# A change to a kernel

A Trainium2 kernel in Tile. Each change is traced through the code before it is run; then its result is given, and at the end why.

## The reference

~~~python
import numpy as np
def setup_inputs():
    return {
        "x": np.random.randn(8192, 8192).astype(np.float32),
    }
def reference(x: np.ndarray) -> np.ndarray:
    return np.var(x, axis=1)
import numpy as _np_drawn
_drawn = setup_inputs
def setup_inputs():
    _np_drawn.random.seed(267945924)
    return _drawn()
~~~

## The kernel

This version passes the check below.

~~~python
from contextlib import ExitStack
import concourse.bass as bass
import concourse.tile as tile
from concourse import mybir
from concourse.masks import make_identity
from concourse._compat import with_exitstack
FP32 = mybir.dt.float32
ACTF = mybir.ActivationFunctionType
ALU = mybir.AluOpType
class Counted:
    def __init__(self, engine, sem):
        self.engine, self.sem, self.n = engine, sem, 0
    def mark(self, ins):
        ins.then_inc(self.sem, 1)
        self.n += 1
        return (self.sem, self.n)
@with_exitstack
def kernel_body(
    ctx: ExitStack,
    tc: tile.TileContext,
    x: bass.AP,
    out: bass.AP,
):
    nc = tc.nc
    P = 128
    n, m = x.shape
    F = nc.vector.BN_STATS_FMAX
    J = 2
    NT = n // (P * J)
    H = m // 2
    SLOTS = 3
    NA = 5120
    x_t = x.rearrange("(t p j) f -> t p (j f)", p=P, j=J)
    out_tj = out.rearrange("(t q) -> t q", q=P * J)
    x_r = x.rearrange("(r p) f -> r p f", p=P)
    out_r = out.rearrange("(r p) -> r p", p=P)
    def sbuf(name, shape):
        return nc.alloc_sbuf_tensor(name, shape, FP32).ap()
    slots = [sbuf(f"slot{i}", [P, J * m]) for i in range(SLOTS)]
    ssq = sbuf("ssq", [P, J, NT])
    means = sbuf("means", [P, J * (SLOTS + 1)])
    mv = [sbuf(f"mv{j}", [P, 33]) for j in range(J)]
    vl = [sbuf(f"vl{j}", [P, P]) for j in range(J)]
    parts = sbuf("parts", [P, 2])
    tmp = sbuf("tmp", [P, 9])
    ident = sbuf("ident", [P, P])
    vs = sbuf("vs", [NT - 1, P, J])
    tail = [2048, 2048, 1024] + [F] * 5 + [F // 2] * 2
    nb = len(tail) - 3
    st = [sbuf("st0", [P, m // F * 6]), sbuf("st1", [P, nb * 6 + 3])]
    pair = nc.alloc_psum_tensor("pair", [P, H], FP32).ap()
    half = sbuf("half", [P, H // 2])
    vp = pair[0 : NT - 1, H - F : H - F + J * P].rearrange("t (j p) -> t j p", j=J)
    stored = nc.alloc_semaphore("stored")
    sem = tc.alloc_semaphore
    V, A, G, T = (Counted(e, sem(f"done_{s}")) for e, s in
                  ((nc.vector, "v"), (nc.scalar, "a"), (nc.gpsimd, "g"), (nc.tensor, "t")))
    landed = [sem(f"landed{i}") for i in range(SLOTS)]
    averaged, gathered = sem("averaged"), sem("gathered")
    sp = nc.sync
    def wait(engine, *marks):
        for s, v in marks:
            engine.wait_ge(s, v)
    def row_sum(acc, src, scale, *marks, junk=None, mark=True):
        wait(nc.vector, *marks)
        w = src.shape[1]
        junk = pair if junk is None else junk
        ins = nc.vector.tensor_tensor_reduce(
            out=junk[:, 0 : w // 2], in0=src[:, 0 : w // 2], in1=src[:, w // 2 : w],
            scale=scale, scalar=0.0, op0=ALU.add, op1=ALU.add, accum_out=acc)
        return V.mark(ins) if mark else ins
    def row_sq(mean, src, acc, *marks):
        wait(nc.scalar, *marks)
        return A.mark(nc.scalar.activation(out=src, in_=src, func=ACTF.Square, bias=mean, scale=-1.0, accum_out=acc))
    def piece(dst, src, *marks):
        wait(sp, *marks)
        s = sem(f"piece{len(pieces)}")
        sp.dma_start(out=dst, in_=src).then_inc(s, 16)
        pieces.append((s, 16))
        return pieces[-1]
    pieces = []
    def rows_of(t):
        return [slots[t % SLOTS][:, j * m : (j + 1) * m] for j in range(J)]
    with tc.tile_critical(no_gpsimd_drain=True):
        wait(nc.gpsimd, G.mark(nc.gpsimd.memset(ident, 0.0)))
        make_identity(nc, ident, nomemset=True)
        nc.gpsimd.memset(st[1][:, nb * 6 : nb * 6 + 1], float(NA))
        for j in range(J):
            nc.gpsimd.memset(mv[j], 0.0)
        nc.gpsimd.memset(ssq[:, :, NT - 1 : NT], 0.0)
        ready = G.mark(nc.gpsimd.memset(tmp, 0.0))
        early = []
        free = [(A.sem, J * (t + 1)) for t in range(NT - 1)]
        for t in range(NT - 2):
            if t >= SLOTS:
                wait(sp, free[t - SLOTS])
            load = sp.dma_start(out=slots[t % SLOTS], in_=x_t[t]).then_inc(landed[t % SLOTS], 16)
            if t < SLOTS:
                early.append(load.ins.name)
        v, a = nc.vector, nc.scalar
        rounds = (NT - 2) // SLOTS
        with v.Fori(0, rounds):
            for s in range(SLOTS):
                for j, row in enumerate(rows_of(s)):
                    c = s * J + j
                    got = [(landed[s], 16)] if j == 0 else []
                    row_sum(means[:, c : c + 1], row, 1.0 / m, *got, mark=False).then_inc(averaged, 1)
                    done = v.drain()
                    if j == 0:
                        done.then_inc(landed[s], -16)
        wait(a, ready)
        a.activation(out=tmp[:, 0:1], in_=ssq[:, 0, NT - 1 : NT], func=ACTF.Square)
        with a.Fori(0, rounds) as i:
            for s in range(SLOTS):
                for j, row in enumerate(rows_of(s)):
                    c = s * J + j
                    a.wait_ge(averaged, 1).then_inc(averaged, -1)
                    a.activation(out=row, in_=row, func=ACTF.Square, bias=means[:, c : c + 1], scale=-1.0,
                                 accum_out=ssq[:, j, bass.ds(i * SLOTS + s, 1)]).then_inc(A.sem, 1)
        A.n = J * (NT - 2)
        t = NT - 2
        whole, rows, c = slots[t % SLOTS], rows_of(t), J * SLOTS
        got = [piece(whole[:, lo:hi], x_t[t, :, lo:hi], *([free[t - SLOTS]] if lo == 0 else []))
               for lo, hi in ((0, m), (m, m + H), (m + H, 2 * m))]
        ok = row_sum(means[:, c : c + 1], rows[0], 1.0 / m, got[0])
        row_sq(means[:, c : c + 1], rows[0], ssq[:, 0, t : t + 1], ok)
        row_sum(parts[:, 0:1], rows[1][:, 0:H], 1.0 / m, got[1], junk=half[:, 0:2048])
        ok = row_sum(parts[:, 1:2], rows[1][:, H:m], 1.0 / m, got[2], ok, junk=pair[:, H // 2 :])
        summed = ok
        wait(a, ok)
        ok = A.mark(a.activation(out=means[:, c + 1 : c + 2], in_=parts[:, 0:1], func=ACTF.Identity,
                                 bias=parts[:, 1:2]))
        all_sq = row_sq(means[:, c + 1 : c + 2], rows[1], ssq[:, 1, t : t + 1], ok)
        r = J * (NT - 1)
        rows = rows_of(NT - 1)
        got = []
        for j, widths in enumerate(([2048] * 4, tail)):
            lo = 0
            for w in widths:
                got.append(((lo, w), piece(rows[j][:, lo : lo + w], x_r[r + j, :, lo : lo + w],
                                           *([free[NT - 1 - SLOTS]] if not got else []))))
                lo += w
        first, second = got[:4], got[4:]
        def bn(j, i, lo, w, *marks):
            wait(nc.vector, *marks)
            return V.mark(nc.vector.bn_stats(out=st[j][:, i * 6 : i * 6 + 6], in_=rows[j][:, lo : lo + w]))
        def variances(j, *marks):
            wait(v, *marks)
            ok = V.mark(v.bn_aggr(out=mv[j][:, 0:2], in_=st[j]))
            wait(v, ok)
            return V.mark(v.transpose(vl[j][:, 0:32], mv[j][:, 1:33]))
        def store(dst, src, *marks):
            wait(sp, *marks)
            return sp.dma_start(out=dst, in_=src).then_inc(stored, 16)
        for i in range(m // F):
            ok = bn(0, i, i * F, F, *([first[i // 4][1]] if i % 4 == 0 else [summed] if i == 1 else [ready] if i == 2 else []))
        k, s2, s3, m_a, d, e, q1, q2, q3 = [tmp[:, i : i + 1] for i in range(9)]
        parts1 = [(rows[1][:, lo : lo + w], ok) for (lo, w), ok in second[:3]]
        ok_k = row_sum(k, parts1[0][0], 1.0 / 2048, parts1[0][1], junk=pair[:, 0:1024])
        sq1 = row_sq(k, parts1[0][0], q1, ok_k)
        lines0 = variances(0, ok)
        wait(nc.tensor, ready, all_sq)
        for j in range(J):
            t_ok = T.mark(nc.tensor.transpose(vp[:, j], ssq[:, j, 0 : NT - 1], ident))
        wait(v, t_ok)
        vs_ok = V.mark(v.tensor_scalar(out=vs.rearrange("t p j -> t j p"), in0=vp, scalar1=1.0 / m, scalar2=None,
                                       op0=ALU.mult))
        ok2 = row_sum(s2, parts1[1][0], 1.0 / NA, parts1[1][1], junk=pair[:, 1024:2048])
        sq2 = row_sq(k, parts1[1][0], q2, ok2)
        ok3 = row_sum(s3, parts1[2][0], 1.0 / NA, parts1[2][1], junk=half)
        sq3 = row_sq(k, parts1[2][0], q3, ok3)
        g = nc.gpsimd
        b = nb * 6
        def small(ins, *marks):
            return G.mark(ins)
        wait(g, ok2)
        ok = small(g.tensor_scalar(out=m_a, in0=k, scalar1=2048.0 / NA, scalar2=0.0, op0=ALU.mult, op1=ALU.add))
        wait(g, ok)
        ok = small(g.tensor_tensor(out=m_a, in0=m_a, in1=s2, op=ALU.add))
        wait(g, ok, ok3)
        ok = small(g.tensor_tensor(out=st[1][:, b + 1 : b + 2], in0=m_a, in1=s3, op=ALU.add))
        wait(g, ok)
        ok = small(g.tensor_tensor(out=d, in0=st[1][:, b + 1 : b + 2], in1=k, op=ALU.subtract))
        wait(g, ok)
        ok = small(g.tensor_tensor(out=e, in0=d, in1=d, op=ALU.mult))
        wait(g, ok)
        ok = small(g.tensor_scalar(out=e, in0=e, scalar1=float(NA), scalar2=0.0, op0=ALU.mult, op1=ALU.add))
        wait(g, ok, sq1)
        ok = small(g.tensor_tensor(out=q1, in0=q1, in1=e, op=ALU.subtract))
        wait(g, ok)
        wait(g, sq2)
        ok = small(g.tensor_tensor(out=q2, in0=q2, in1=q1, op=ALU.add))
        wait(g, ok, sq3)
        g_ok = small(g.tensor_tensor(out=st[1][:, b + 2 : b + 3], in0=q3, in1=q2, op=ALU.add))
        for i, ((lo, w), ok) in enumerate(second[3:]):
            ok = bn(1, i, lo, w, ok, *([g_ok] if i == nb - 1 else []))
        ok = variances(1, ok)
        for b, (eng, copy) in enumerate(((v, v.tensor_copy), (a, a.copy), (g, g.tensor_copy)), 1):
            wait(eng, ok)
            copy(out=vl[1][0:1, b * 32 : b * 32 + 32], in_=vl[1][b * 32 : b * 32 + 1, 0:32]).then_inc(gathered, 1)
        store(out_r[r].rearrange("(b k) -> b k", k=32), vl[0][0::32, 0:32], lines0)
        store(out_tj[0:16], vs[0:16], vs_ok)
        store(out_tj[16 : NT - 1], vs[16 : NT - 1])
        last = store(out_r[r + 1 : r + 2], vl[1][0:1, :], (gathered, 3)).ins.name
    tc.close()
    tc.compile()
    blocks = nc.main_func.blocks
    nc.gpsimd.wait_ge(stored, 64).then_inc(stored, -64)
    inner = next(blk for blk in blocks if any(ins.name == last for ins in blk.instructions))
    leave = next(blk for blk in blocks if "after_critical" in blk.name)
    said = [ins for ins in leave.instructions if ins.engine == sp.engine][:2]
    leave.instructions = [ins for ins in leave.instructions if ins not in said]
    at = [ins.name for ins in inner.instructions].index(last) - 1
    inner.instructions = inner.instructions[:at] + said + inner.instructions[at:]
    loads = []
    for blk in blocks:
        for i in reversed(range(len(blk.instructions))):
            if blk.instructions[i].name in early:
                loads.insert(0, blk.instructions.pop(i))
    entry = blocks[0].instructions
    at = next(i for i, ins in enumerate(entry)
              if ins.engine == sp.engine and isinstance(ins, mybir.InstDrain))
    for i, ins in enumerate(loads):
        entry.insert(at + i, ins)
_INS = ['x']
_OUTS = [((8192,), 'float32')]
def kernel(**inputs):
    import numpy as _np
    import concourse.bacc as _bacc
    import concourse.tile as _tile
    from concourse import mybir as _mybir
    from concourse.bass_utils import run_bass_kernel_spmd as _run
    nc = _bacc.Bacc("TRN2", target_bir_lowering=False, num_devices=1)
    arrays, args = {}, []
    for name in _INS:
        a = _np.ascontiguousarray(inputs[name])
        if a.dtype.kind in "iu":
            a = a.astype(_np.int64)
        arrays[f"in_{name}_dram"] = a
        args.append(nc.dram_tensor(f"in_{name}_dram", a.shape, _mybir.dt.from_np(a.dtype), kind="ExternalInput").ap())
    for i, (shape, dtype) in enumerate(_OUTS):
        dt = _mybir.dt.from_np(_np.dtype(dtype))
        args.append(nc.dram_tensor(f"out_{i}_dram", shape, dt, kind="ExternalOutput").ap())
    with _tile.TileContext(nc) as tc:
        kernel_body(tc, *args)
    r = _run(nc, [arrays], core_ids=[0])
    got = tuple(r.results[0][f"out_{i}_dram"] for i in range(len(_OUTS)))
    return got[0]
~~~

## The check

Each version is built for the chip and then run in the instruction-level simulator with its race detector on. The run must end, and the outputs must be finite and agree with the reference within bounds. A version can fail by a data race, a semaphore race, a deadlock, NaN or inf, wrong values, a read of memory that it has not written, or a refusal by the build. The simulator fills memory that was never written with NaN and refuses most reads of bytes that still belong to an earlier tile. Tile gives a tile its slot at its first write; tiles of one tag take their slots in the order in which the code first writes them, while other ready work may be reordered; a deadlock over slots is found when the kernel is built.

## Change 1, to the kernel above

~~~diff
--- before.py
+++ after.py
@@ -5,6 +5,7 @@
 from concourse.masks import make_identity
 from concourse._compat import with_exitstack
 FP32 = mybir.dt.float32
+BF16 = mybir.dt.bfloat16
 ACTF = mybir.ActivationFunctionType
 ALU = mybir.AluOpType
 class Counted:
@@ -29,28 +30,30 @@
     NT = n // (P * J)
     H = m // 2
     SLOTS = 3
-    NA = 5120
+    K = 1024
     x_t = x.rearrange("(t p j) f -> t p (j f)", p=P, j=J)
     out_tj = out.rearrange("(t q) -> t q", q=P * J)
     x_r = x.rearrange("(r p) f -> r p f", p=P)
     out_r = out.rearrange("(r p) -> r p", p=P)
     def sbuf(name, shape):
         return nc.alloc_sbuf_tensor(name, shape, FP32).ap()
-    slots = [sbuf(f"slot{i}", [P, J * m]) for i in range(SLOTS)]
-    ssq = sbuf("ssq", [P, J, NT])
-    means = sbuf("means", [P, J * (SLOTS + 1)])
-    mv = [sbuf(f"mv{j}", [P, 33]) for j in range(J)]
-    vl = [sbuf(f"vl{j}", [P, P]) for j in range(J)]
-    parts = sbuf("parts", [P, 2])
-    tmp = sbuf("tmp", [P, 9])
+    rows_all = sbuf("rows", [P, SLOTS * J * m])
+    slots = [rows_all[:, i * J * m : (i + 1) * J * m] for i in range(SLOTS)]
+    ssq = sbuf("ssq", [P, J * NT])
+    means = sbuf("means", [P, J * SLOTS])
+    mv, vl = sbuf("mv", [P, 33]), sbuf("vl", [P, P])
+    tmp = sbuf("tmp", [P, 32])
     ident = sbuf("ident", [P, P])
-    vs = sbuf("vs", [NT - 1, P, J])
-    tail = [2048, 2048, 1024] + [F] * 5 + [F // 2] * 2
-    nb = len(tail) - 3
-    st = [sbuf("st0", [P, m // F * 6]), sbuf("st1", [P, nb * 6 + 3])]
-    pair = nc.alloc_psum_tensor("pair", [P, H], FP32).ap()
-    half = sbuf("half", [P, H // 2])
-    vp = pair[0 : NT - 1, H - F : H - F + J * P].rearrange("t (j p) -> t j p", j=J)
+    vs, line = sbuf("vs", [NT - 1, P, J]), sbuf("line", [1, P])
+    tail = [("B", 3 * F), ("A", 2048), ("B", 3 * F), ("A", 1344), ("A", 704), ("B", 384), ("B", 352), ("B", 288)]
+    NA = sum(w for by, w in tail if by == "A")
+    nb = sum(-(-w // F) for by, w in tail if by == "B")
+    st = sbuf("st", [P, nb * 6 + 3])
+    junk_p = nc.alloc_psum_tensor("junk_p", [P, H], FP32).ap()
+    junk_s = nc.alloc_sbuf_tensor("junk_s", [P, H], BF16).ap()
+    turned = junk_p[:, H - F : H]
+    vp = turned[0 : NT - 1, 0 : J * P].rearrange("t (j p) -> t j p", j=J)
+    lp = turned[0:1, J * P : J * P + P]
     stored = nc.alloc_semaphore("stored")
     sem = tc.alloc_semaphore
     V, A, G, T = (Counted(e, sem(f"done_{s}")) for e, s in
@@ -61,17 +64,17 @@
     def wait(engine, *marks):
         for s, v in marks:
             engine.wait_ge(s, v)
-    def row_sum(acc, src, scale, *marks, junk=None, mark=True):
+    def row_sum(acc, src, scale, junk, *marks, mark=True):
         wait(nc.vector, *marks)
         w = src.shape[1]
-        junk = pair if junk is None else junk
         ins = nc.vector.tensor_tensor_reduce(
-            out=junk[:, 0 : w // 2], in0=src[:, 0 : w // 2], in1=src[:, w // 2 : w],
+            out=junk, in0=src[:, 0 : w // 2], in1=src[:, w // 2 : w],
             scale=scale, scalar=0.0, op0=ALU.add, op1=ALU.add, accum_out=acc)
         return V.mark(ins) if mark else ins
-    def row_sq(mean, src, acc, *marks):
+    def row_sq(mean, src, acc, *marks, out=None):
         wait(nc.scalar, *marks)
-        return A.mark(nc.scalar.activation(out=src, in_=src, func=ACTF.Square, bias=mean, scale=-1.0, accum_out=acc))
+        return A.mark(nc.scalar.activation(out=src if out is None else out, in_=src, func=ACTF.Square, bias=mean,
+                                           scale=-1.0, accum_out=acc))
     def piece(dst, src, *marks):
         wait(sp, *marks)
         s = sem(f"piece{len(pieces)}")
@@ -84,10 +87,8 @@
     with tc.tile_critical(no_gpsimd_drain=True):
         wait(nc.gpsimd, G.mark(nc.gpsimd.memset(ident, 0.0)))
         make_identity(nc, ident, nomemset=True)
-        nc.gpsimd.memset(st[1][:, nb * 6 : nb * 6 + 1], float(NA))
-        for j in range(J):
-            nc.gpsimd.memset(mv[j], 0.0)
-        nc.gpsimd.memset(ssq[:, :, NT - 1 : NT], 0.0)
+        nc.gpsimd.memset(st[:, nb * 6 : nb * 6 + 1], float(NA))
+        nc.gpsimd.memset(mv, 0.0)
         ready = G.mark(nc.gpsimd.memset(tmp, 0.0))
         early = []
         free = [(A.sem, J * (t + 1)) for t in range(NT - 1)]
@@ -104,104 +105,119 @@
                 for j, row in enumerate(rows_of(s)):
                     c = s * J + j
                     got = [(landed[s], 16)] if j == 0 else []
-                    row_sum(means[:, c : c + 1], row, 1.0 / m, *got, mark=False).then_inc(averaged, 1)
-                    done = v.drain()
-                    if j == 0:
-                        done.then_inc(landed[s], -16)
+                    junk = junk_s if j else junk_p
+                    row_sum(means[:, c : c + 1], row, 1.0 / m, junk, *got, mark=False).then_inc(averaged, 1)
+                v.drain().then_inc(landed[s], -16)
         wait(a, ready)
-        a.activation(out=tmp[:, 0:1], in_=ssq[:, 0, NT - 1 : NT], func=ACTF.Square)
+        a.activation(out=tmp[:, 31:32], in_=tmp[:, 30:31], func=ACTF.Square)
         with a.Fori(0, rounds) as i:
-            for s in range(SLOTS):
-                for j, row in enumerate(rows_of(s)):
-                    c = s * J + j
-                    a.wait_ge(averaged, 1).then_inc(averaged, -1)
-                    a.activation(out=row, in_=row, func=ACTF.Square, bias=means[:, c : c + 1], scale=-1.0,
-                                 accum_out=ssq[:, j, bass.ds(i * SLOTS + s, 1)]).then_inc(A.sem, 1)
+            with a.Fori(0, J * SLOTS) as c:
+                a.wait_ge(averaged, 1).then_inc(averaged, -1)
+                row = rows_all[:, bass.ds(c * m, m)]
+                a.activation(out=row, in_=row, func=ACTF.Square, bias=means[:, bass.ds(c, 1)], scale=-1.0,
+                             accum_out=ssq[:, bass.ds(i * (J * SLOTS) + c, 1)]).then_inc(A.sem, 1)
         A.n = J * (NT - 2)
         t = NT - 2
-        whole, rows, c = slots[t % SLOTS], rows_of(t), J * SLOTS
-        got = [piece(whole[:, lo:hi], x_t[t, :, lo:hi], *([free[t - SLOTS]] if lo == 0 else []))
-               for lo, hi in ((0, m), (m, m + H), (m + H, 2 * m))]
-        ok = row_sum(means[:, c : c + 1], rows[0], 1.0 / m, got[0])
-        row_sq(means[:, c : c + 1], rows[0], ssq[:, 0, t : t + 1], ok)
-        row_sum(parts[:, 0:1], rows[1][:, 0:H], 1.0 / m, got[1], junk=half[:, 0:2048])
-        ok = row_sum(parts[:, 1:2], rows[1][:, H:m], 1.0 / m, got[2], ok, junk=pair[:, H // 2 :])
-        summed = ok
-        wait(a, ok)
-        ok = A.mark(a.activation(out=means[:, c + 1 : c + 2], in_=parts[:, 0:1], func=ACTF.Identity,
-                                 bias=parts[:, 1:2]))
-        all_sq = row_sq(means[:, c + 1 : c + 2], rows[1], ssq[:, 1, t : t + 1], ok)
+        part = []
+        for j in range(J):
+            part.append(piece(rows_of(t)[j], x_t[t, :, j * m : (j + 1) * m], *([free[t - SLOTS]] if j == 0 else [])))
         r = J * (NT - 1)
         rows = rows_of(NT - 1)
-        got = []
-        for j, widths in enumerate(([2048] * 4, tail)):
+        third, last_row = [], []
+        for j, (widths, got) in enumerate((([H, H], third), ([w for _, w in tail], last_row))):
             lo = 0
             for w in widths:
-                got.append(((lo, w), piece(rows[j][:, lo : lo + w], x_r[r + j, :, lo : lo + w],
-                                           *([free[NT - 1 - SLOTS]] if not got else []))))
+                ok = piece(rows[j][:, lo : lo + w], x_r[r + j, :, lo : lo + w],
+                           *([free[NT - 1 - SLOTS]] if not third else []))
+                got.append((rows[j][:, lo : lo + w], ok))
                 lo += w
-        first, second = got[:4], got[4:]
-        def bn(j, i, lo, w, *marks):
-            wait(nc.vector, *marks)
-            return V.mark(nc.vector.bn_stats(out=st[j][:, i * 6 : i * 6 + 6], in_=rows[j][:, lo : lo + w]))
-        def variances(j, *marks):
-            wait(v, *marks)
-            ok = V.mark(v.bn_aggr(out=mv[j][:, 0:2], in_=st[j]))
-            wait(v, ok)
-            return V.mark(v.transpose(vl[j][:, 0:32], mv[j][:, 1:33]))
+        g = nc.gpsimd
+        cols = iter(range(30))
+        def col():
+            i = next(cols)
+            return tmp[:, i : i + 1]
+        def small(*marks, two=None, **args):
+            wait(g, *marks)
+            return G.mark(g.tensor_tensor(**args) if two is None else g.tensor_scalar(scalar2=two, **args))
+        def excess(k, w, rest, n, *marks, mean=None):
+            d, e = col(), col()
+            if mean is None:
+                ok = small(*marks, out=d, in0=k, scalar1=w / n - 1.0, two=rest, op0=ALU.mult, op1=ALU.add)
+            else:
+                ok = small(*marks, out=d, in0=mean, in1=k, op=ALU.subtract)
+            return e, small(ok, out=e, in0=d, scalar1=float(n), two=d, op0=ALU.mult, op1=ALU.mult)
+        junks = [[junk[:, 0 : K // 2], junk[:, K // 2 : H]] for junk in (junk_p, junk_s)]
+        spare = rows_of(NT - 3)
+        for j, row in enumerate(rows_of(t)):
+            k, rest = col(), col()
+            c = J * t + j
+            k_ok = row_sum(k, row[:, 0:K], 1.0 / K, junks[j][0], part[j])
+            r_ok = row_sum(rest, row[:, K:m], 1.0 / m, junks[j][1])
+            summed = r_ok
+            q = col()
+            q_ok = row_sq(k, row, q, k_ok, out=spare[j])
+            first_sq = q_ok if j == 0 else first_sq
+            e, ok = excess(k, K, rest, m, r_ok)
+            full = small(ok, q_ok, out=ssq[:, c : c + 1], in0=q, in1=e, op=ALU.subtract)
+        k, rest, qa, qb, sm = [col() for _ in range(5)]
+        k_ok = row_sum(k, third[0][0], 2.0 / m, junk_p[:, 0 : H // 2], third[0][1], summed)
+        qa_ok = row_sq(k, third[0][0], qa, k_ok)
+        r_ok = row_sum(rest, third[1][0], 1.0 / m, junk_s[:, 0 : H // 2], third[1][1])
+        qb_ok = row_sq(k, third[1][0], qb, third[1][1], first_sq, out=spare[0][:, 0:H])
+        e, ok = excess(k, H, rest, m, r_ok)
+        ok = small(ok, qa_ok, out=sm, in0=qa, in1=e, op=ALU.subtract)
+        line_ok = small(ok, qb_ok, out=ssq[:, r : r + 1], in0=qb, in1=sm, op=ALU.add)
+        wait(nc.tensor, ready, full)
+        for j in range(J):
+            t_ok = T.mark(nc.tensor.transpose(vp[:, j], ssq[:, j : r : J], ident))
+        wait(nc.tensor, line_ok)
+        l_ok = T.mark(nc.tensor.transpose(lp, ssq[:, r : r + 1], ident))
+        spare = iter((None, spare[0][:, H : H + 1344], spare[0][:, H + 1344 : H + 2048]))
+        i, k, part_ok, mean = 0, None, [], st[:, nb * 6 + 1 : nb * 6 + 2]
+        spots = iter((junk_p[:, H // 2 : H // 2 + 1024], junk_s[:, H // 2 : H // 2 + 672],
+                      junk_s[:, H // 2 + 672 : H // 2 + 672 + 352]))
+        for n_piece, ((by, w), (src, got)) in enumerate(zip(tail, last_row)):
+            if by == "A":
+                acc, q = col(), col()
+                ok = row_sum(acc, src, 1.0 / (w if k is None else NA), next(spots), got)
+                if k is None:
+                    k, k_w, k_ok = acc, w, ok
+                part_ok.append((acc, ok, q, row_sq(k, src, q, k_ok, got, out=next(spare))))
+            else:
+                for at in range(0, w, F):
+                    final = n_piece == len(tail) - 1
+                    wait(v, got, *([g_ok] if final else []))
+                    ok = V.mark(v.bn_stats(out=st[:, i * 6 : i * 6 + 6], in_=src[:, at : min(at + F, w)]))
+                    i += 1
+            if n_piece == 1:
+                wait(v, t_ok)
+                vs_ok = V.mark(v.tensor_scalar(out=vs.rearrange("t p j -> t j p"), in0=vp, scalar1=1.0 / m,
+                                               scalar2=None, op0=ALU.mult))
+            if len(part_ok) == 3 and by == "A":
+                (_, ok1, q1, q1_ok), (s2, ok2, q2, q2_ok), (s3, ok3, q3, q3_ok) = part_ok
+                sm, sm2 = col(), col()
+                g_ok = small(ok2, out=sm, in0=k, scalar1=k_w / NA, two=s2, op0=ALU.mult, op1=ALU.add)
+                g_ok = small(g_ok, ok3, out=mean, in0=sm, in1=s3, op=ALU.add)
+                e, g_ok = excess(k, None, None, NA, g_ok, mean=mean)
+                g_ok = small(g_ok, q1_ok, out=q1, in0=q1, in1=e, op=ALU.subtract)
+                g_ok = small(g_ok, q2_ok, out=sm2, in0=q2, in1=q1, op=ALU.add)
+                g_ok = small(g_ok, q3_ok, out=st[:, nb * 6 + 2 : nb * 6 + 3], in0=q3, in1=sm2, op=ALU.add)
+        wait(a, l_ok)
+        row_ok = A.mark(a.activation(out=line, in_=lp, func=ACTF.Copy, scale=1.0 / m))
+        wait(v, ok)
+        ok = V.mark(v.bn_aggr(out=mv[:, 0:2], in_=st))
+        wait(v, ok)
+        ok = V.mark(v.transpose(vl[:, 0:32], mv[:, 1:33]))
+        for b, (eng, copy) in enumerate(((v, v.tensor_copy), (a, a.copy), (g, g.tensor_copy)), 1):
+            wait(eng, ok)
+            copy(out=vl[0:1, b * 32 : b * 32 + 32], in_=vl[b * 32 : b * 32 + 1, 0:32]).then_inc(gathered, 1)
         def store(dst, src, *marks):
             wait(sp, *marks)
             return sp.dma_start(out=dst, in_=src).then_inc(stored, 16)
-        for i in range(m // F):
-            ok = bn(0, i, i * F, F, *([first[i // 4][1]] if i % 4 == 0 else [summed] if i == 1 else [ready] if i == 2 else []))
-        k, s2, s3, m_a, d, e, q1, q2, q3 = [tmp[:, i : i + 1] for i in range(9)]
-        parts1 = [(rows[1][:, lo : lo + w], ok) for (lo, w), ok in second[:3]]
-        ok_k = row_sum(k, parts1[0][0], 1.0 / 2048, parts1[0][1], junk=pair[:, 0:1024])
-        sq1 = row_sq(k, parts1[0][0], q1, ok_k)
-        lines0 = variances(0, ok)
-        wait(nc.tensor, ready, all_sq)
-        for j in range(J):
-            t_ok = T.mark(nc.tensor.transpose(vp[:, j], ssq[:, j, 0 : NT - 1], ident))
-        wait(v, t_ok)
-        vs_ok = V.mark(v.tensor_scalar(out=vs.rearrange("t p j -> t j p"), in0=vp, scalar1=1.0 / m, scalar2=None,
-                                       op0=ALU.mult))
-        ok2 = row_sum(s2, parts1[1][0], 1.0 / NA, parts1[1][1], junk=pair[:, 1024:2048])
-        sq2 = row_sq(k, parts1[1][0], q2, ok2)
-        ok3 = row_sum(s3, parts1[2][0], 1.0 / NA, parts1[2][1], junk=half)
-        sq3 = row_sq(k, parts1[2][0], q3, ok3)
-        g = nc.gpsimd
-        b = nb * 6
-        def small(ins, *marks):
-            return G.mark(ins)
-        wait(g, ok2)
-        ok = small(g.tensor_scalar(out=m_a, in0=k, scalar1=2048.0 / NA, scalar2=0.0, op0=ALU.mult, op1=ALU.add))
-        wait(g, ok)
-        ok = small(g.tensor_tensor(out=m_a, in0=m_a, in1=s2, op=ALU.add))
-        wait(g, ok, ok3)
-        ok = small(g.tensor_tensor(out=st[1][:, b + 1 : b + 2], in0=m_a, in1=s3, op=ALU.add))
-        wait(g, ok)
-        ok = small(g.tensor_tensor(out=d, in0=st[1][:, b + 1 : b + 2], in1=k, op=ALU.subtract))
-        wait(g, ok)
-        ok = small(g.tensor_tensor(out=e, in0=d, in1=d, op=ALU.mult))
-        wait(g, ok)
-        ok = small(g.tensor_scalar(out=e, in0=e, scalar1=float(NA), scalar2=0.0, op0=ALU.mult, op1=ALU.add))
-        wait(g, ok, sq1)
-        ok = small(g.tensor_tensor(out=q1, in0=q1, in1=e, op=ALU.subtract))
-        wait(g, ok)
-        wait(g, sq2)
-        ok = small(g.tensor_tensor(out=q2, in0=q2, in1=q1, op=ALU.add))
-        wait(g, ok, sq3)
-        g_ok = small(g.tensor_tensor(out=st[1][:, b + 2 : b + 3], in0=q3, in1=q2, op=ALU.add))
-        for i, ((lo, w), ok) in enumerate(second[3:]):
-            ok = bn(1, i, lo, w, ok, *([g_ok] if i == nb - 1 else []))
-        ok = variances(1, ok)
-        for b, (eng, copy) in enumerate(((v, v.tensor_copy), (a, a.copy), (g, g.tensor_copy)), 1):
-            wait(eng, ok)
-            copy(out=vl[1][0:1, b * 32 : b * 32 + 32], in_=vl[1][b * 32 : b * 32 + 1, 0:32]).then_inc(gathered, 1)
-        store(out_r[r].rearrange("(b k) -> b k", k=32), vl[0][0::32, 0:32], lines0)
         store(out_tj[0:16], vs[0:16], vs_ok)
         store(out_tj[16 : NT - 1], vs[16 : NT - 1])
-        last = store(out_r[r + 1 : r + 2], vl[1][0:1, :], (gathered, 3)).ins.name
+        store(out_r[r : r + 1], line, row_ok)
+        last = store(out_r[r + 1 : r + 2], vl[0:1, :], (gathered, 3)).ins.name
     tc.close()
     tc.compile()
     blocks = nc.main_func.blocks
~~~

### Trace

1. The diff in order.
 - `BF16` is added and `NA = 5120` gives way to `K = 1024`.
 - The three slots become views of `rows_all`. `ssq` becomes [P, 64] and `means` [P, 6]. `tmp` has 32 columns, and `line` is new.
 - `junk_p` (PSUM, all 8 banks) and `junk_s` (SBUF, bf16) replace `pair` and `half`. `turned` is columns 3584:4096 of `junk_p`.
 - `row_sum` takes `junk` by position, and `row_sq` takes `out`. One memset of `mv` replaces two, and the `ssq` memset goes.
 - The vector loop has one drain per slot, which also carries `landed[s]` -16. The scalar loop is nested and indexed by register.
 - Tile 30, row block 62 and row block 63 are rewritten with `col`, `small` and `excess`. A separate transpose into `lp`, the stores and the final gather follow.

2. Shapes. NT=32, m=8192, H=4096 and F=512. The tail is 1536+2048+1536+1344+704+384+352+288 = 8192. NA=2048+1344+704=4096, and nb=3+3+1+1+1=9, so `st` has 57 columns, which is 19 triples with the last at 54..56. Closed.

3. Space per partition: 196608 + 8192 + 256 + 24 + 132 + 512 + 128 + 512 + 1024 + 512 + 228 = 208128 bytes. The Trainium skill's page on SBUF gives about 208 KiB usable, so about 4,700 bytes remain before padding. The total is also slightly below the old kernel's.

4. Do the nested indices match? For t=3i+s, row c=2s+j reads `c*m` and writes `i*6+c`=2t+j. First trip: i=0, c=0 gives column 0. Middle: i=5, c=3 gives column 33, which is t=16, j=1. Last: i=9, c=5 gives column 59. `ssq[:, j : r : J]` with r=62 takes 31 columns ending at 60 or 61, and tile 30 writes 60 and 61. Closed.

5. Does dropping a drain expose `junk`? Within a slot, j=0 writes `junk_p` and j=1 writes `junk_s`. The drain comes before either is written again. Closed.

6. Does the moved decrement race? The j=1 row sum increments `averaged`, scalar squares, `A.sem` reaches 2(t+1), and SP can load t+3 while the drain's `landed[s]` -16 is still pending. The counter could go 16, 32, 16. Vector's next `wait_ge(landed[s], 16)` follows its own decrement in program order, and the load is ordered after the previous wait. A full 16 is still required, because the decrement leaves only the new load's counts. `averaged` similarly mixes one engine's additions with another's subtraction. The value is right; a strict checker might object to the lost ordering.

7. Tile 30 is slot 0, tile 31 slot 1 and `spare` slot 2. The halves are 512 and 3584 columns in each junk, matching 1024/2 and 7168/2. `tmp` columns written by vector come after the pool memset: `ready` → scalar → `A.sem` ≥ 56 → SP → `part[0]` → vector. Columns used: 10+7+6+2+2=27 of 30. Closed.

8. Is `out=spare[j]` ordered? Scalar's earlier in-place square of tile 29 wrote the same bytes. The new write waits `k_ok`, whose chain reaches only `free[27]`, A ≥ 56, while tile 29's marks are 59 and 60. No semaphore separates these two scalar writes, only the queue. The skill's page on PSUM calls the ScalarE queue strict FIFO. The later overwrite by `qb` explicitly waits `first_sq`, so this pair has weaker protection than its neighbour. Nothing reads the discarded squares, so values are unaffected provided the loop's square has already read its input; a checker that does not order one engine's writes would report it.

9. Arithmetic. `excess` forms d = k(w/n-1)+rest = mean-k and e = n·d·d, and Q-e is the centred sum. For block 62, k is scaled by 2/m and `rest` by 1/m, which is right. For the tail, mean = k·2048/4096+s2+s3, also right. Each `small` waits the one before it. Closed.

10. Vector junk in the tail: `junk_p[0:2048]` after `summed`, then `junk_s[0:2048]`, `junk_p[2048:3072]`, `junk_s[2048:2720]` and `junk_s[2720:3072]`. None overlap without `summed` between them. The PSUM writes touch banks 0 to 5, so bank 7 is free of junk once `full` holds. Closed.

11. Bank 7 itself. `vp` is columns 3584:3840 on partitions 0:31, and `lp` is 3840:3968 on partition 0. Both lie in bank 7, quadrant 0. TensorE does `wait(nc.tensor, line_ok)` and then transposes into `lp`. Vector does `wait(v, t_ok)` at `n_piece == 1` and reads `vp` with `v.tensor_scalar`. Does `line_ok` come after that read? It depends on vector's `r_ok`, on `qa_ok`, and on `qb_ok`, all of which can complete before vector reaches the `vp` read. `vs_ok` is waited only by SP. Does the `vp` read come after `l_ok`? It waits only `t_ok`, the mark of the first two transposes. So neither direction is ordered.

12. The same bank has a third party: `a.activation(out=line, in_=lp, ...)` waits `l_ok` and can coincide with vector's `vp` read. The Trainium skill's page on PSUM says different engines on one bank × quadrant collide even at disjoint columns, reads against reads included. `tile_critical` leaves ordering to these waits. The old kernel finished both of its transposes before its vector read and had no later bank 7 writer, so this is new.

13. Remaining places. `vl` and `mv` are written after `g_ok`, and the gather counts to 3. Four stores make 64. `line` is written before `row_ok`. The bf16 `out` of the reduction keeps an fp32 `accum_out`. These close, apart from how the build views bf16 there, on which the skill does not say.

14. Weighing. Values look right and no cycle appears. The firmest fault is the unordered bank 7 pair of step 11, with step 12 beside it; step 8 would be reported under the same heading. Step 6 is a weaker semaphore suspicion. The forecast is a data race through the shared PSUM bank, tempered by whether the detector judges by bank or by bytes.

Verdict before the run: it fails with a data race (chance of passing: 42 in 100).

### Result

The version failed with a data race.

~~~text
RaceCondition: Single-core race (core 0)
WRITE(rows) without proper synchronization with prior op WRITE(rows) which is Activation instruction #60, but this WRITE is only synchronized with Activation instructions through #57.
Prior Instruction I-154 : ACT Activation out=[dt.float32@rows_set:R[Activation_tmp_327][[49152, 128], [1, 8192]], dt.float32@ssq_set:R[Activation_tmp_335][[64, 128], [1, 1]]] in=[dt.float32@rows_set:R[Activation_tmp_327][[49152, 128], [1, 8192]], dt.float32@means_set:R[Activation_tmp_339][[6, 128], [1, 1]], -1, 0] func=ActivationFunctionType.Square  update:S[done_a]++1
Current Instruction I-177 : ACT Activation wait:S[done_v]>=1 out=[dt.float32@rows_set+32768:[[49152, 128], [1, 8192]], dt.float32@tmp_set+2:[[32, 128], [1, 1]]] in=[dt.float32@rows_set:[[49152, 128], [1, 8192]], dt.float32@tmp_set:[[32, 128], [1, 1]], -1, 0] func=ActivationFunctionType.Square  update:S[done_a]++1
~~~

## Trying a fix

Step 8 found this fault. Prior I-154, #60, is tile 29's row 0 square, counting the warm-up as #1; current I-177 reuses `spare[0]`, offset 32768, synchronized only through #57. Waiting for count 60 covers both rows. Steps 11 and 12's unordered bank 7 accesses are mended too.

~~~diff
--- before.py
+++ after.py
@@ -156,5 +156,5 @@
             summed = r_ok
             q = col()
-            q_ok = row_sq(k, row, q, k_ok, out=spare[j])
+            q_ok = row_sq(k, row, q, k_ok, free[NT - 3], out=spare[j])
             first_sq = q_ok if j == 0 else first_sq
             e, ok = excess(k, K, rest, m, r_ok)
@@ -171,6 +171,4 @@
         for j in range(J):
             t_ok = T.mark(nc.tensor.transpose(vp[:, j], ssq[:, j : r : J], ident))
-        wait(nc.tensor, line_ok)
-        l_ok = T.mark(nc.tensor.transpose(lp, ssq[:, r : r + 1], ident))
         spare = iter((None, spare[0][:, H : H + 1344], spare[0][:, H + 1344 : H + 2048]))
         i, k, part_ok, mean = 0, None, [], st[:, nb * 6 + 1 : nb * 6 + 2]
@@ -203,4 +201,6 @@
                 g_ok = small(g_ok, q2_ok, out=sm2, in0=q2, in1=q1, op=ALU.add)
                 g_ok = small(g_ok, q3_ok, out=st[:, nb * 6 + 2 : nb * 6 + 3], in0=q3, in1=sm2, op=ALU.add)
+        wait(nc.tensor, line_ok, vs_ok)
+        l_ok = T.mark(nc.tensor.transpose(lp, ssq[:, r : r + 1], ident))
         wait(a, l_ok)
         row_ok = A.mark(a.activation(out=line, in_=lp, func=ACTF.Copy, scale=1.0 / m))
~~~

`free[NT - 3]` is `done_a` at 60, so tile 29's squares finish before either spare row is overwritten. The `lp` transpose now follows `vs_ok`, and the scalar read follows `l_ok`, which separates the bank 7 accesses. `vs_ok` depends only on the first transposes, so no wait cycle appears, and no space is added. The remaining risk is a later fault in the rewritten tail that this race hid. Chance of passing: 84 in 100.

The patched version passed the check.

The run confirms that the check accepts the patched version, which was not run on a chip. The wait cures the reported fault. The `lp` hunk was not tested alone. The forecast's "depends only on the first transposes" is false: vector reaches that read after waiting for the first two tail pieces too. Still no cycle arises.

## Why change 1 failed

The check does not take ScalarE's queue order alone as ordering these two writes, as the message shows. Before the change `row_sq` had `out=src`, so tile 30's squares never wrote slot 2.

Harm on a chip from the reported pair is unlikely. The ScalarE queue is strict FIFO, as step 8 notes, which alone does not prove completion order. However, neither set of squares is read from slot 2, so their order cannot alter an output, provided the loop's square has already read its input.

The trace in hindsight. Step 8 holds the real cause. Step 14 is false in forecasting the race "through the shared PSUM bank": the reported writes are in SBUF, a pair it ranked lower. The result settles step 8's doubt about same-engine writes. Step 9's "Each `small` waits the one before it" is too broad: the first `small` of each chain waits only vector's mark (`r_ok` or `ok2`), harmlessly, because it reads nothing that the previous chain wrote and writes a fresh column of `tmp`, which that chain neither read nor wrote.

The unordered bank 7 accesses of steps 11 and 12 stand in the failing version and could collide on a chip. Whether the checker would have reported them was not run. The patched version keeps step 6's decrement, so the check accepts it; the load's increment is ordered after the wait that did not count it.

To carry over. When a change redirects an output into bytes that earlier code wrote, check that a semaphore wait reaching the mark of the last write there, or a drain between two writes of one engine, orders the new write after it. Queue order on ScalarE is not enough for the check between two such writes. When it packs another tile into a PSUM bank, check every cross-engine pair by bank and quadrant.
